# A change to a kernel

A Trainium2 kernel in Tile. Each change is traced through the code before it is run; then its result is given, and at the end why.

## The inputs

From the reference program:

~~~python
D_MODEL = 1024
BATCH = 1
SEQ = 2048
DEPTH = 1
CHUNK = 128
D_MIX = D_MODEL
GA_GROUPS = 4
GA_WIDTH = D_MIX // 4
GA_HEAD = GA_WIDTH // GA_GROUPS
MB_HEADS = 4
MB_WIDTH = 3 * D_MIX // 8
MB_HEAD = MB_WIDTH // MB_HEADS
MB_CONV = 4
SC_HEADS = 6
SC_WIDTH = D_MIX - GA_WIDTH - MB_WIDTH
SC_HEAD = SC_WIDTH // SC_HEADS
EPS = 1e-6
IN_SPLITS = (GA_WIDTH,) * 3 + (MB_WIDTH,) * 5 + (MB_HEADS,) * 2 + (SC_WIDTH,) * 4
D_IN = sum(IN_SPLITS)
kernel_name = "hybrid_gmlp_mlstm_stickbreaking_block"
_first_inputs = setup_inputs
_narrow_inputs = setup_inputs
~~~

The reference program's inputs, by name, type and shape:

~~~text
x: float32 [1, 2048, 1024]
c: float32 [1, 1024]
norm_g: float32 [1, 1024]
w_ada: float32 [1, 1024, 3072]
b_ada: float32 [1, 3072]
w_in: float32 [1, 1024, 4232]
ga_v_norm: float32 [1, 4, 64]
ga_ws: float32 [1, 4, 128, 128]
ga_bs: float32 [1, 4, 128]
mb_conv_w: float32 [1, 4, 768]
mb_conv_b: float32 [1, 768]
mb_b_i: float32 [1, 4]
mb_b_f: float32 [1, 4]
mb_h_norm: float32 [1, 4, 96]
sc_q_norm: float32 [1, 64]
sc_k_norm: float32 [1, 64]
w_out: float32 [1, 1024, 1024]
~~~

## The kernel

This version passes the check below.

~~~python
from contextlib import ExitStack, contextmanager
import concourse.bass as bass
import concourse.tile as tile
from concourse import mybir
from concourse.masks import make_identity
from concourse._compat import with_exitstack
F32 = mybir.dt.float32
F32R = mybir.dt.float32r
BF16 = mybir.dt.bfloat16
AF = mybir.ActivationFunctionType
ALU = mybir.AluOpType
AX = mybir.AxisListType
PSUM = bass.MemoryType.PSUM
DRAM = bass.MemoryType.DRAM
P = 128
SEQ = 2048
NT = SEQ // P
D = 1024
KT = D // P
EPS = 1e-6
BLOCKS = [5, 5, 6]
WMAX = 392
STK = -30
T5 = 6
OFF = dict(au=0, av=256, az=512, bq=768, bk=1152, bv=1536, bo=1920, bz=2304, bi=2688,
           cq=2696, ck=3080, cv=3464, cz=3848)
@with_exitstack
def hybrid_block_kernel(ctx: ExitStack, tc: tile.TileContext, x, c, norm_g, w_ada, b_ada, w_in,
                        ga_v_norm, ga_ws, ga_bs, mb_conv_w, mb_conv_b, mb_b_i, mb_b_f, mb_h_norm,
                        sc_q_norm, sc_k_norm, w_out, out):
    nc = tc.nc
    NBMAX = max(BLOCKS)
    HIGH = [-300]
    const = ctx.enter_context(tc.tile_pool(name="const", bufs=1))
    dram = ctx.enter_context(tc.tile_pool(name="scratch", bufs=1, space=DRAM))
    qkT_d = dram.tile([768, SEQ], F32, name="qkT_d")
    vb_d = dram.tile([SEQ, 4 * 97], F32, name="vb_d")
    gate_d = dram.tile([SEQ, 768], F32, name="gate_d")
    y_d = dram.tile([SEQ, 640], F32, name="y_d")
    ga_d = dram.tile([1, D], F32, name="ga_d")
    yb_d = dram.tile([P, 384], F32, name="yb_d")
    c_d = dram.tile([96, 4 * 97], F32, name="c_d")
    m_d = dram.tile([1, 64 * P], F32, name="m_d")
    k_d = [dram.tile([P, 2, SEQ], F32, name=f"k_d{p}") for p in range(3)]
    v_d = [dram.tile([P, NT, 2, P], F32, name=f"v_d{p}") for p in range(3)]
    ident = const.tile([P, P], F32, name="ident")
    make_identity(nc, ident)
    fold = const.tile([P, 64], F32, name="fold")
    nc.vector.tensor_tensor(fold, ident[:, 0:64], ident[:, 64:128], ALU.add)
    neghalf = const.tile([P, 16], F32, name="neghalf")
    nc.gpsimd.memset(neghalf, -0.5)
    ones_sq = const.tile([P, P], F32, name="ones_sq")
    nc.vector.memset(ones_sq, 1.0)
    ones_row = ones_sq[0:1, :]
    prm = const.tile([P, 36], F32, name="prm")
    wsT = const.tile([P, 4, P], F32, name="wsT")
    vn_bc = const.tile([P, 256], F32, name="vn_bc")
    hn_bc = const.tile([P, 384], F32, name="hn_bc")
    bif_bc = const.tile([P, 2, 4], F32, name="bif_bc")
    c_act = const.tile([P, KT], F32, name="c_act")
    hscale = const.tile([P, D], F32, name="hscale")
    hshift = const.tile([P, D], F32, name="hshift")
    halo = const.tile([P, 6, 3], F32, name="halo")
    nc.gpsimd.memset(halo, 0.0)
    gates = const.tile([P, 2, NT, 4], F32, name="gates")
    gT = const.tile([P, 64], F32, name="gT")
    ex = const.tile([P, 3, 64], F32, name="ex")
    decay = const.tile([P, 64], F32, name="decay")
    R_CW, R_CB, R_BS, R_GQ, R_GK = 0, 24, 30, 34, 35
    ps_ctx = ExitStack()
    pj_ctx = ExitStack()
    pproj = pj_ctx.enter_context(tc.tile_pool(name="pproj", bufs=3, space=PSUM, side="right"))
    pz = ps_ctx.enter_context(tc.tile_pool(name="pz", bufs=2, space=PSUM))
    pat = ps_ctx.enter_context(tc.tile_pool(name="pat", bufs=2, space=PSUM))
    pav = ps_ctx.enter_context(tc.tile_pool(name="pav", bufs=1, space=PSUM))
    lw = ExitStack()
    stg_p = lw.enter_context(tc.tile_pool(name="stg", bufs=2))
    wr_p = lw.enter_context(tc.tile_pool(name="wr", bufs=11))
    rs = ExitStack()
    rp = rs.enter_context(tc.tile_pool(name="rp", bufs=1, side="right"))
    stk = rs.enter_context(tc.tile_pool(name="stk", bufs=2, side="right"))
    tmp = rs.enter_context(tc.tile_pool(name="tmp", bufs=2, side="right"))
    Qst = rp.tile([P, NBMAX, 2, 2, P], F32R, name="Qst")
    @contextmanager
    def prio(off):
        p0 = tc.cur_priority
        tc.cur_priority = p0 + off
        yield
        tc.cur_priority = p0 + (tc.cur_priority - p0 - off)
    def flat(t):
        return t.rearrange("p a t -> p (a t)")
    def t512(name):
        return flat(tmp.tile([P, 4, P], F32, tag="t512", bufs=T5, name=name))
    xtiles = {}
    def load_x(i, j, halves=None):
        if halves is None:
            if j % 4 < 2:
                xt = tmp.tile([P, D], F32, tag="xt", name=f"xt{i}")
            else:
                xt = stk.tile([P, D], F32, tag="aT", bufs=3, name=f"xt{i}")
            nc.sync.dma_start(xt, x[0, i * P:(i + 1) * P, :])
            xtiles[i] = [[xt], None]
        else:
            for hh in range(2):
                nc.sync.dma_start(halves[hh], x[0, i * P:(i + 1) * P, hh * 512:(hh + 1) * 512])
            xtiles[i] = [halves, None]
    def rms_x(i):
        parts = xtiles[i][0]
        ssq = tmp.tile([P, 2], F32, tag="ssq", bufs=6, name=f"ssq{i}")
        for n, xp in enumerate(parts):
            junk = tmp.tile([P, D], BF16, tag="t512", bufs=T5, name=f"junk{i}_{n}")
            nc.scalar.activation(junk[:, :xp.shape[1]], xp, AF.Square, accum_out=ssq[:, n:n + 1])
        s0 = ssq[:, 0:1]
        if len(parts) == 2:
            nc.gpsimd.tensor_tensor(s0, s0, ssq[:, 1:2], ALU.add)
        nc.gpsimd.tensor_scalar(s0, s0, 1.0 / D, EPS, ALU.mult, ALU.add)
        nc.gpsimd.tensor_tensor(s0, s0, neghalf[:, 0:1], ALU.pow)
        xtiles[i][1] = s0
    def x_cols(i, c0, c1):
        parts = xtiles[i][0]
        return parts[0][:, c0:c1] if len(parts) == 1 else parts[c0 // 512][:, c0 % 512:(c1 - 1) % 512 + 1]
    def mod_x(i, c0, c1, eng=None):
        xc = x_cols(i, c0, c1)
        nc.vector.scalar_tensor_tensor(xc, xc, xtiles[i][1], hscale[:, c0:c1], ALU.mult, ALU.mult)
        (eng or nc.gpsimd).tensor_tensor(xc, xc, hshift[:, c0:c1], ALU.add)
    def vg_halves(i):
        return [tmp.tile([P, 2 * NBMAX * 64], F32, tag=tag, bufs=1, name=f"x{i}{tag}")[:, 0:512] for tag in ("va", "gu")]
    def get_x(i, j):
        load_x(i, j % 2)
        rms_x(i)
        for hh in range(len(xtiles[i][0])):
            w = D // len(xtiles[i][0])
            mod_x(i, hh * w, (hh + 1) * w)
    ntag = [0]
    split = {}
    def load_w(src, segs, kp):
        st = stg_p.tile([P, 2, WMAX], F32, tag="st", name=f"st{ntag[0]}_{kp}")
        o = 0
        for c0, w in segs:
            nc.sync.dma_start(st[:, :, o:o + w],
                              src[kp * 256:(kp + 1) * 256, c0:c0 + w].rearrange("(a p) f -> p a f", p=P))
            o += w
        return st
    def weights(src, segs, kps=range(KT // 2), staged=None):
        W = sum(w for _, w in segs)
        tiles = []
        key = segs[0][0]
        made = split.setdefault(key, {})
        for kp in kps:
            if kp * 2 in made:
                for k in (2 * kp, 2 * kp + 1):
                    wt = wr_p.tile([P, 2, WMAX], F32R, tag="wr", name=f"wr{ntag[0]}_{k}")
                    nc.sync.dma_start(wt[:, :, :W].bitcast(F32), made[k])
                    tiles.append(wt)
                continue
            st = staged[kp] if staged else load_w(src, segs, kp)
            for a in range(2):
                wt = wr_p.tile([P, 2, WMAX], F32R, tag="wr", name=f"wr{ntag[0]}_{kp}_{a}")
                nc.scalar.copy(wt[:, 0, :W], st[:, a, :W])
                (nc.vector if a == 0 else nc.gpsimd).tensor_tensor(
                    wt[:, 1, :W], st[:, a, :W], wt[:, 0, :W].bitcast(F32), ALU.subtract)
                made[2 * kp + a] = dram.tile([P, 2, W], F32, name=f"w_d{key}_{2 * kp + a}")
                nc.sync.dma_start(made[2 * kp + a], wt[:, :, :W].bitcast(F32))
                tiles.append(wt)
        ntag[0] += 1
        return tiles
    def c_segs(p):
        segs = [(OFF["cq"] + p * P, P), (OFF["ck"] + p * P, P), (OFF["cv"] + p * P, P)]
        return segs + [(OFF["bi"], 8)] if p == 0 else segs
    ht_p = lw.enter_context(tc.tile_pool(name="ht", bufs=1))
    hT = ht_p.tile([P, 2, KT, NBMAX * P], F32R, name="hT")
    wad_buf = [big[:, hh * 4:hh * 4 + 4, :] for big in
               [rp.tile([P, 8, 512], F32, tag=f"kv{n}", name=f"wad{n}") for n in range(2)] for hh in range(2)]
    rows = tmp.tile([36, P], F32, tag="t512", bufs=T5, name="rows")
    crow = tmp.tile([8, P], F32, tag="t512", bufs=T5, name="crow")
    brow = [stk.tile([P, 512], F32, tag="bb", bufs=4, name=f"brow{n}") for n in range(4)]
    for n in (2, 0, 3, 1):
        nc.gpsimd.memset(brow[n], 0.0)
    g_bc = [stk.tile([P, 512], F32, tag="be", bufs=3, name=f"g_bc{n}") for n in range(2)]
    def ada_load(half):
        for n, c0 in enumerate((1024 + 512 * half, 512 * half)):
            for hh in range(2):
                nc.sync.dma_start(wad_buf[2 * n + hh], w_ada[0, 512 * hh:512 * hh + 512, c0:c0 + 512]
                                  .rearrange("(k p) f -> p k f", p=P))
    def ada(half):
        cs = slice(half * 512, half * 512 + 512)
        for n, c0 in enumerate((1024 + 512 * half, 512 * half)):
            pa = flat(pat.tile([P, 4, P], F32, tag="at", name=f"pada{half}_{n}"))
            acc = brow[c0 // 512]
            w0, w1 = wad_buf[2 * n], wad_buf[2 * n + 1]
            for k in range(6):
                nc.vector.scalar_tensor_tensor(acc, (w0 if k < 4 else w1)[:, k % 4, :], c_act[:, k:k + 1], acc,
                                               ALU.mult, ALU.add)
            for k in (6, 7):
                nc.tensor.matmul(pa, lhsT=c_act[:, k:k + 1].to_broadcast([P, P]), rhs=w1[:, k % 4, :],
                                 start=k == 6, stop=False)
            nc.tensor.matmul(pa, lhsT=ones_sq, rhs=acc, start=False, stop=True)
            if n == 0:
                nc.vector.scalar_tensor_tensor(hscale[:, cs], pa, 1.0, g_bc[half], ALU.add, ALU.mult)
            else:
                nc.scalar.copy(hshift[:, cs], pa)
    nc.sync.dma_start(crow, c.rearrange("o (k p) -> (o k) p", p=P))
    for n in (2, 0, 3, 1):
        nc.sync.dma_start(brow[n][0:1, :], b_ada[:, n * 512:(n + 1) * 512])
    ada_load(0)
    for n in range(2):
        nc.sync.dma_start(g_bc[n], norm_g[:, n * 512:(n + 1) * 512].broadcast_to([P, 512]))
    nc.gpsimd.dma_start(rows[R_CW:R_CW + 24, :], mb_conv_w.rearrange("o t (m p) -> (o t m) p", p=P))
    nc.gpsimd.dma_start(rows[R_CB:R_CB + 6, :], mb_conv_b.rearrange("o (m p) -> (o m) p", p=P))
    nc.gpsimd.dma_start(rows[R_BS:R_BS + 4, :], ga_bs.rearrange("o g p -> (o g) p"))
    for r, gsrc in ((R_GQ, sc_q_norm), (R_GK, sc_k_norm)):
        for hh in range(2):
            nc.gpsimd.dma_start(rows[r:r + 1, hh * 64:(hh + 1) * 64], gsrc)
    pcr = pat.tile([P, 4, P], F32, tag="at", name="pcr")
    nc.tensor.transpose(pcr[:, 0, 0:8], crow, ident[0:8, 0:8])
    sg0 = tmp.tile([P, KT], F32, tag="sg", bufs=1, name="sg0")
    nc.scalar.activation(sg0, pcr[:, 0, 0:8], AF.Sigmoid)
    nc.vector.tensor_tensor(c_act, pcr[:, 0, 0:8], sg0, ALU.mult)
    NB0 = BLOCKS[0]
    staged = {}
    for j in range(NB0):
        halves = None
        if j == 4:
            halves = vg_halves(4)
        elif j == 5:
            halves = [t512(f"x5_{hh}") for hh in range(2)]
        load_x(j, j, halves)
        if j < 2:
            staged[j] = load_w(w_in[0], c_segs(0), j)
    ada(0)
    for j in range(NB0):
        rms_x(j)
        if j == 0:
            wt0 = weights(w_in[0], c_segs(0), range(0, 2), staged)
    ada_load(1)
    pr = pat.tile([P, 4, P], F32, tag="at", name="pr")
    nc.tensor.transpose(pr[:, 0, 0:36], rows, ident[0:36, 0:36])
    nc.vector.tensor_copy(prm, pr[:, 0, 0:36])
    nc.vector.tensor_scalar(prm[:, R_GQ:R_GQ + 1], prm[:, R_GQ:R_GQ + 1], 0.125, None, ALU.mult)
    for j in (2, 3):
        staged[j] = load_w(w_in[0], c_segs(0), j)
    def hT_half(i, j, hh):
        cols = slice(j * P, (j + 1) * P)
        ks = slice(hh * 4, hh * 4 + 4)
        pt = (pat.tile([P, 4, P], F32, tag="at", name=f"pt{i}_{hh}") if i < BLOCKS[0] else
              pproj.tile([P, 512], F32, tag="proj", name=f"pt{i}_{hh}").rearrange("p (k t) -> p k t", k=4))
        for k in range(4):
            kk = hh * 4 + k
            nc.tensor.transpose(pt[:, k, :], x_cols(i, kk * P, (kk + 1) * P), ident)
        nc.scalar.copy(hT[:, 0, ks, cols], pt)
        nc.vector.tensor_tensor(hT[:, 1, ks, cols], pt, hT[:, 0, ks, cols].bitcast(F32), ALU.subtract)
    def proj_tc(ps, wt, j, W, ks=range(KT)):
        cols = slice(j * P, (j + 1) * P)
        for k in ks:
            nc.tensor.matmul(ps, lhsT=hT[:, 0, k, cols], rhs=wt[k][:, 0, :W], start=k == 0, stop=False)
            nc.tensor.matmul(ps, lhsT=hT[:, 0, k, cols], rhs=wt[k][:, 1, :W], start=False, stop=False)
            nc.tensor.matmul(ps, lhsT=hT[:, 1, k, cols], rhs=wt[k][:, 0, :W], start=False, stop=k == KT - 1)
            yield 3 * W / 2.4
    def c_proj(b, t0, nb, p):
        segs = c_segs(p)
        W = sum(w for _, w in segs)
        if t0 > 0:
            T0 = t0 * P
            for s0 in range(0, T0, 512):
                s1 = min(s0 + 512, T0)
                nc.sync.dma_start(Kst[:, :, s0:s1].bitcast(F32), k_d[p][:, :, s0:s1])
                nc.sync.dma_start(Vst[:, s0 // P:s1 // P].bitcast(F32), v_d[p][:, s0 // P:s1 // P])
        with prio(HIGH[0]):
            wt = weights(w_in[0], segs)
        for j in range(nb):
            ps = pproj.tile([P, 512], F32, tag="proj", name=f"pc{p}_{t0 + j}")
            yield from proj_tc(ps[:, :W], wt, j, W)
            nxt = c_evac(b, t0, p, j, ps)
            next(nxt)
            if j > 0:
                run(prev)
            prev = nxt
        run(prev)
    def c_evac(b, t0, p, j, ps):
        i = t0 + j
        if p == 0:
            nc.vector.tensor_tensor(gates[:, :, i, :], ps[:, 384:392].rearrange("p (a h) -> p a h", a=2),
                                    bif_bc, ALU.add)
        sq = tmp.tile([P, 4, 64], F32, tag="sq", bufs=1, name=f"sq{p}_{i}")
        nc.scalar.activation(sq.rearrange("p a d -> p (a d)"), ps[:, 0:256], AF.Square)
        rr = tmp.tile([P, 4], F32, tag="rr", name=f"rr{p}_{i}")
        nc.vector.tensor_reduce(rr, sq, AX.X, ALU.add)
        nc.gpsimd.tensor_scalar(rr, rr, 1.0 / 64, EPS, ALU.mult, ALU.add)
        nc.gpsimd.tensor_tensor(rr, rr, neghalf[:, 0:4], ALU.pow)
        nc.scalar.copy(Vst[:, i, :, 0:64], ps[:, 256:384].rearrange("p (h d) -> p h d", h=2))
        nc.vector.tensor_tensor(Vst[:, i, :, 64:128], ps[:, 256:384].rearrange("p (h d) -> p h d", h=2),
                                Vst[:, i, :, 0:64].bitcast(F32), ALU.subtract)
        qk = tmp.tile([P, 4, 2, 64], F32, tag="t512", bufs=T5, name=f"qk{p}_{i}")
        nc.vector.tensor_tensor(qk, ps[:, 0:256].rearrange("p (a d) -> p a d", a=4).unsqueeze(2)
                                .to_broadcast([P, 4, 2, 64]),
                                rr.unsqueeze(2).unsqueeze(3).to_broadcast([P, 4, 2, 64]), ALU.mult)
        yield
        pt = pat.tile([P, 4, P], F32, tag="at", name=f"pq{p}_{i}")
        for a in range(4):
            nc.tensor.transpose(pt[:, a, :], qk[:, a].rearrange("p r d -> p (r d)"), ident)
        ks = Kst[:, :, i * P:(i + 1) * P]
        gq, gk = prm[:, R_GQ:R_GQ + 1], prm[:, R_GK:R_GK + 1]
        nc.scalar.activation(ks, pt[:, 2:4, :], AF.Copy, scale=gk)
        nc.scalar.activation(Qst[:, j, 0], pt[:, 0:2, :], AF.Copy, scale=gq)
        nc.vector.scalar_tensor_tensor(ks[64:128], pt[64:128, 2:4, :], gk[64:128], ks[64:128].bitcast(F32),
                                       ALU.mult, ALU.subtract)
        nc.vector.scalar_tensor_tensor(Qst[:, j, 1], pt[:, 0:2, :], gq, Qst[:, j, 0].bitcast(F32),
                                       ALU.mult, ALU.subtract)
        if b < len(BLOCKS) - 1:
            nc.sync.dma_start(k_d[p][:, :, i * P:(i + 1) * P], ks.bitcast(F32))
            nc.sync.dma_start(v_d[p][:, i], Vst[:, i].bitcast(F32))
    def stick(p, t0, nb):
        units = []
        for j in range(nb):
            for h in range(2):
                s1 = t0 + j + 1
                while s1 > 0:
                    s0 = (s1 - 1) // 4 * 4
                    units.append((t0 + j, j, h, s0, s1))
                    s1 = s0
        carry = {}
        acc = {}
        outs = {}
        st = {}
        st_count = []
        def front(u):
            i, j, h, s0, s1 = u
            w = (s1 - s0) * P
            nm = f"{p}_{i}_{h}_{s0}"
            z = pz.tile([P, 512], F32, tag="z", name=f"z{nm}")
            kk = Kst[:, h, s0 * P:s1 * P]
            nc.tensor.matmul(z[:, :w], lhsT=Qst[:, j, 0, h, :], rhs=kk, start=True, stop=False)
            nc.tensor.matmul(z[:, :w], lhsT=Qst[:, j, 1, h, :], rhs=kk, start=False, stop=True)
            bb = stk.tile([P, 513], F32, tag="bb", bufs=4, name=f"bb{nm}")
            be = stk.tile([P, 512], F32, tag="be", bufs=3, name=f"be{nm}")
            nc.gpsimd.memset(bb[:, w:w + 1], 1.0)
            nc.scalar.activation(bb[:, :w], z[:, :w], AF.Sigmoid, scale=-1.0)
            nc.scalar.activation(be[:, :w], z[:, :w], AF.Sigmoid)
            if s1 == i + 1:
                nc.gpsimd.affine_select(out=bb[:, w - P:w], in_=bb[:, w - P:w], pattern=[[-1, P]],
                                        compare_op=ALU.is_gt, fill=1.0, base=0, channel_multiplier=1)
                nc.gpsimd.affine_select(out=be[:, w - P:w], in_=be[:, w - P:w], pattern=[[-1, P]],
                                        compare_op=ALU.is_gt, fill=0.0, base=0, channel_multiplier=1)
            rev = bb[:, 0:w + 1][:, ::-1]
            nc.vector.tensor_tensor_scan(rev, rev, rev, carry.get((i, h), 1.0), ALU.mult, ALU.bypass)
            carry[i, h] = bb[:, 0:1]
            eng = nc.gpsimd if len(st_count) % 2 else nc.vector
            st_count.append(0)
            eng.tensor_tensor(be[:, :w], be[:, :w], bb[:, 1:w + 1], ALU.mult)
            st[u] = [be, None]
            return 2 * w / 2.4
        def middle(u):
            i, j, h, s0, s1 = u
            nm = f"{p}_{i}_{h}_{s0}"
            be = st[u][0]
            nb_ = s1 - s0
            at = pat.tile([P, 4, P], F32, tag="at", name=f"at{nm}")
            for s in range(nb_):
                nc.tensor.transpose(at[:, s, :], be[:, s * P:(s + 1) * P], ident)
            aT = stk.tile([P, 4, 2, P], F32R, tag="aT", bufs=3, name=f"aT{nm}")
            nc.scalar.copy(aT[:, :nb_, 0, :], at[:, :nb_, :])
            nc.vector.tensor_tensor(aT[:, :nb_, 1, :], at[:, :nb_, :], aT[:, :nb_, 0, :].bitcast(F32), ALU.subtract)
            st[u][1] = aT
            return nb_ * 109
        def back(u):
            i, j, h, s0, s1 = u
            aT = st.pop(u)[1]
            if s1 == i + 1:
                acc[i, h] = pav.tile([P, 4, P], F32, tag="av", name=f"av{p}_{i}_{h}")[:, 0:2, :]
            av = acc[i, h]
            nb_ = s1 - s0
            for s in range(nb_ - 1, -1, -1):
                nc.tensor.matmul(flat(av), lhsT=Vst[:, s0 + s, h, :], rhs=flat(aT[:, s]),
                                 start=(s0 + s == i), stop=(s0 + s == 0))
            if s0 == 0:
                t1 = stk.tile([P, P], F32, tag="avs", name=f"avs{p}_{i}_{h}")
                nc.scalar.copy(t1, av[:, 1, :])
                t2 = stk.tile([P, P], F32, tag="avt", name=f"avt{p}_{i}_{h}")
                nc.vector.tensor_tensor(t2, av[:, 0, :], t1, ALU.add)
                outs[i, h] = t2
            return nb_ * 109
        def fin(u):
            i, j, h, s0, s1 = u
            if s0 != 0 or h != 1:
                return 0
            py = flat(pat.tile([P, 4, P], F32, tag="at", name=f"py{p}_{i}"))
            for hh in range(2):
                nc.tensor.matmul(py[:, hh * 64:(hh + 1) * 64], lhsT=outs.pop((i, hh)), rhs=fold, start=True, stop=True)
            yc = stk.tile([P, P], F32, tag="yc", bufs=1, name=f"yc{p}_{i}")
            nc.scalar.copy(yc, py[:, 0:P])
            nc.sync.dma_start(y_d[i * P:(i + 1) * P, 256 + p * P:256 + (p + 1) * P], yc)
            return 430
        N = len(units)
        for n in range(N + 3):
            for lag, fn in ((0, front), (1, middle), (2, back), (3, fin)):
                if 0 <= n - lag < N:
                    yield fn(units[n - lag])
    def stick_cost(t0, nb):
        return sum(2 * ((i + 1) * (2 * P / 2.4 + 218) + 215) for i in range(t0, t0 + nb))
    def bqk_proj(t0, nb, half):
        with prio(HIGH[0]):
            wt = weights(w_in[0], [(OFF["bq"] + half * 384, 384)])
        n = nb * P // 2
        for mm in range(3):
            m = half * 3 + mm
            for q in range(2):
                ps = pproj.tile([P, 512], F32, tag="proj", name=f"pb{m}_{t0}_{q}")
                mc = slice(mm * P, (mm + 1) * P)
                tcs = slice(q * n, (q + 1) * n)
                for k in range(KT):
                    nc.tensor.matmul(ps[:, :n], lhsT=wt[k][:, 0, mc], rhs=hT[:, 0, k, tcs], start=k == 0, stop=False)
                    nc.tensor.matmul(ps[:, :n], lhsT=wt[k][:, 0, mc], rhs=hT[:, 1, k, tcs], start=False, stop=False)
                    nc.tensor.matmul(ps[:, :n], lhsT=wt[k][:, 1, mc], rhs=hT[:, 0, k, tcs], start=False,
                                     stop=k == KT - 1)
                    yield 3 * n / 2.4
                xb = tmp.tile([P, 64 * NBMAX + 3], F32, tag="xb", name=f"xb{m}_{t0}_{q}")
                nc.gpsimd.tensor_copy(xb[:, 0:3], halo[:, m, :])
                nc.scalar.copy(xb[:, 3:3 + n], ps[:, :n])
                nc.gpsimd.tensor_copy(halo[:, m, :], xb[:, n:n + 3])
                acc = t512(f"acc{m}_{t0}_{q}")
                nc.scalar.activation(acc[:, :n], ps[:, :n], AF.Identity, scale=prm[:, R_CW + 18 + m:R_CW + 19 + m],
                                     bias=prm[:, R_CB + m:R_CB + m + 1])
                for tap in range(3):
                    cw = prm[:, R_CW + tap * 6 + m:R_CW + tap * 6 + m + 1]
                    nc.vector.scalar_tensor_tensor(acc[:, :n], xb[:, tap:tap + n], cw, acc[:, :n], ALU.mult, ALU.add)
                sg = t512(f"sgc{m}_{t0}_{q}")
                nc.scalar.activation(sg[:, :n], acc[:, :n], AF.Sigmoid)
                nc.vector.scalar_tensor_tensor(acc[:, :n], acc[:, :n], 1.0 if m < 3 else 96.0 ** -0.5, sg[:, :n],
                                               ALU.mult, ALU.mult)
                nc.sync.dma_start(qkT_d[m * P:(m + 1) * P, t0 * P + q * n:t0 * P + (q + 1) * n], acc[:, :n])
    def bv_proj(t0, nb):
        with prio(HIGH[0]):
            wt = weights(w_in[0], [(OFF["bv"], 384)])
        for j in range(nb):
            i = t0 + j
            ps = pproj.tile([P, 512], F32, tag="proj", name=f"pv{i}")
            yield from proj_tc(ps[:, :384], wt, j, 384)
            vb = t512(f"vb{i}")
            vv = vb[:, 0:388].rearrange("p (h e) -> p h e", h=4)
            nc.gpsimd.memset(vv[:, :, 96:97], 1.0)
            nc.scalar.copy(vv[:, :, 0:96], ps[:, :384].rearrange("p (h e) -> p h e", h=4))
            nc.sync.dma_start(vb_d[i * P:(i + 1) * P, :], vb[:, 0:388])
    def bg_proj(t0, nb, half):
        c0 = half * 192
        with prio(HIGH[0]):
            wt = weights(w_in[0], [(OFF["bo"] + c0, 192), (OFF["bz"] + c0, 192)])
        for j in range(nb):
            i = t0 + j
            ps = pproj.tile([P, 512], F32, tag="proj", name=f"pg{half}_{i}")
            yield from proj_tc(ps[:, :384], wt, j, 384)
            sg = t512(f"sgg{half}_{i}")
            nc.scalar.activation(sg[:, 0:384], ps[:, 0:384], AF.Sigmoid)
            g = t512(f"gg{half}_{i}")
            nc.vector.tensor_tensor(g[:, 0:192], ps[:, 192:384], sg[:, 192:384], ALU.mult)
            nc.gpsimd.tensor_tensor(sg[:, 0:192], sg[:, 0:192], hn_bc[:, c0:c0 + 192], ALU.mult)
            nc.gpsimd.tensor_tensor(g[:, 0:192], g[:, 0:192], sg[:, 0:192], ALU.mult)
            nc.sync.dma_start(gate_d[i * P:(i + 1) * P, c0:c0 + 192], g[:, 0:192])
    def cz_proj(t0, nb):
        with prio(HIGH[0]):
            wt = weights(w_in[0], [(OFF["cz"], 384)])
        for j in range(nb):
            i = t0 + j
            ps = pproj.tile([P, 512], F32, tag="proj", name=f"pcz{i}")
            yield from proj_tc(ps[:, :384], wt, j, 384)
            sg = t512(f"sgz{i}")
            nc.scalar.activation(sg[:, 0:384], ps[:, 0:384], AF.Sigmoid)
            nc.vector.tensor_tensor(sg[:, 0:384], ps[:, 0:384], sg[:, 0:384], ALU.mult)
            nc.sync.dma_start(gate_d[i * P:(i + 1) * P, 384:768], sg[:, 0:384])
    def a_proj(t0, nb, p):
        with prio(HIGH[0]):
            wt = weights(w_in[0], [(OFF["au"] + p * P, P), (OFF["av"] + p * P, P), (OFF["az"] + p * P, P)])
        va = tmp.tile([P, 2, NBMAX, 64], F32, tag="va", bufs=1, name=f"va{p}_{t0}")
        gu = tmp.tile([P, 2, NBMAX, 64], F32, tag="gu", bufs=1, name=f"gu{p}_{t0}")
        for j in range(nb):
            i = t0 + j
            ps = pproj.tile([P, 512], F32, tag="proj", name=f"pa{p}_{i}")
            yield from proj_tc(ps[:, :384], wt, j, 384)
            t1 = t512(f"ta{p}_{i}")
            t2 = t512(f"tb{p}_{i}")
            nc.scalar.activation(t1[:, 0:256], ps[:, 0:256], AF.Square)
            nc.vector.tensor_scalar(t1[:, 0:256], t1[:, 0:256], 0.044715, 1.0, ALU.mult, ALU.add)
            nc.vector.tensor_tensor(t1[:, 0:256], ps[:, 0:256], t1[:, 0:256], ALU.mult)
            nc.scalar.activation(t1[:, 0:256], t1[:, 0:256], AF.Sigmoid, scale=1.5957691216057308)
            nc.scalar.activation(t1[:, 256:384], ps[:, 256:384], AF.Sigmoid)
            nc.vector.tensor_tensor(t2[:, 0:384], ps[:, 0:384], t1[:, 0:384], ALU.mult)
            nc.gpsimd.tensor_tensor(gu[:, :, j, :], t2[:, 0:128].rearrange("p (g d) -> p g d", g=2),
                                    t2[:, 256:384].rearrange("p (g d) -> p g d", g=2), ALU.mult)
            nc.scalar.activation(t1[:, 0:128], t2[:, 128:256], AF.Square)
            rr = tmp.tile([P, 2], F32, tag="rra", name=f"rra{p}_{i}")
            nc.vector.tensor_reduce(rr, t1[:, 0:128].rearrange("p (g d) -> p g d", g=2), AX.X, ALU.add)
            nc.gpsimd.tensor_scalar(rr, rr, 1.0 / 64, EPS, ALU.mult, ALU.add)
            nc.gpsimd.tensor_tensor(rr, rr, neghalf[:, 0:2], ALU.pow)
            for g in range(2):
                nc.vector.scalar_tensor_tensor(va[:, g, j, :], t2[:, 128 + g * 64:192 + g * 64], rr[:, g:g + 1],
                                               vn_bc[:, p * P + g * 64:p * P + g * 64 + 64], ALU.mult, ALU.mult)
        for g in range(2):
            n = nb * 64
            psp = flat(pat.tile([P, 4, P], F32, tag="at", name=f"psp{p}_{t0}_{g}"))
            nc.tensor.matmul(psp[:, :n], lhsT=wsT[:, 2 * p + g, :], rhs=va[:, g, 0:nb, :].rearrange("p j d -> p (j d)"),
                             start=True, stop=True)
            bs = prm[:, R_BS + 2 * p + g:R_BS + 2 * p + g + 1]
            gg = gu[:, g, 0:nb, :].rearrange("p j d -> p (j d)")
            nc.vector.scalar_tensor_tensor(gg, psp[:, :n], bs, gg, ALU.add, ALU.mult)
            c0 = (2 * p + g) * 64
            nc.sync.dma_start(y_d[t0 * P:(t0 + nb) * P, c0:c0 + 64].rearrange("(j p) d -> p j d", p=P),
                              gu[:, g, 0:nb, :])
    def gating():
        big = tmp.tile([P, D], F32, tag="xt", name="g_all")
        slot = [0]
        def t_(tag, shape=None):
            if shape is not None:
                return tmp.tile(shape, F32, tag=tag, bufs=1, name=tag)
            slot[0] += 1
            return big[0:64, (slot[0] - 1) * P:slot[0] * P]
        pg = flat(pat.tile([P, 4, P], F32, tag="at", name="pgate"))
        nc.tensor.transpose(pg[0:64, 0:128], gates[:, 0].rearrange("p i h -> p (i h)"), ident)
        nc.tensor.transpose(pg[0:64, 128:256], gates[:, 1].rearrange("p i h -> p (i h)"), ident)
        iT, fT = t_("g_i"), t_("g_f")
        nc.vector.tensor_copy(iT, pg[0:64, 0:128])
        nc.vector.tensor_copy(fT, pg[0:64, 128:256])
        e, u, r = t_("g_e"), t_("g_u"), t_("g_r")
        nc.scalar.activation(e, fT, AF.Abs)
        nc.scalar.activation(e, e, AF.Exp, scale=-1.0)
        nc.vector.tensor_scalar(u, e, 1.0, None, ALU.add)
        nc.vector.tensor_scalar(r, u, -1.0, None, ALU.add)
        nc.vector.tensor_tensor(e, e, r, ALU.subtract)
        nc.vector.reciprocal(r, u)
        nc.vector.tensor_tensor(e, e, r, ALU.mult)
        nc.scalar.activation(u, u, AF.Ln)
        nc.vector.tensor_tensor(u, u, e, ALU.add)
        nc.vector.scalar_tensor_tensor(fT, fT, 0.0, u, ALU.min, ALU.subtract)
        bc_, g, cg = t_("g_b"), t_("g_g"), t_("g_c")
        nc.vector.tensor_tensor_scan(bc_, fT, fT, 0.0, ALU.add, ALU.bypass)
        nc.vector.tensor_tensor(g, iT, bc_, ALU.subtract)
        nc.vector.tensor_tensor_scan(cg, g, g, -3.0e38, ALU.max, ALU.bypass)
        yield 0
        pr2 = flat(pat.tile([P, 4, P], F32, tag="at", name="pgrow"))
        nc.tensor.transpose(pr2[0:1, 0:64], bc_[:, 127:128], ident[0:64, 0:64])
        nc.tensor.transpose(pr2[0:1, 64:128], cg[:, 127:128], ident[0:64, 0:64])
        row = t512("g_row")[0:1, 0:320].rearrange("p (a r) -> p a r", a=5)
        nc.vector.tensor_copy(row[:, 0:2, :].rearrange("p a r -> p (a r)"), pr2[0:1, 0:128])
        for h in range(4):
            nc.vector.tensor_tensor_scan(row[:, 2, h::4], row[:, 1, h::4], row[:, 0, h::4], 0.0, ALU.max, ALU.add)
        nc.vector.memset(row[:, 3, 0:4], 0.0)
        nc.vector.tensor_copy(row[:, 3, 4:64], row[:, 2, 0:60])
        nc.vector.tensor_tensor(row[:, 4, :], row[:, 3, :], row[:, 1, :], ALU.max)
        nc.vector.tensor_tensor(row[:, 2, :], row[:, 3, :], row[:, 4, :], ALU.subtract)
        nc.scalar.activation(row[:, 2, :], row[:, 2, :], AF.Exp)
        yield 0
        pc = flat(pat.tile([P, 4, P], F32, tag="at", name="pgcol"))
        nc.tensor.matmul(pc[0:64, 0:1], lhsT=row[:, 3, :], rhs=ones_row[:, 0:1], start=True, stop=True)
        nc.tensor.matmul(pc[0:64, 1:2], lhsT=row[:, 4, :], rhs=ones_row[:, 0:1], start=True, stop=True)
        nc.tensor.matmul(pc[:, 64:128], lhsT=ones_row, rhs=row[:, 2, :], start=True, stop=True)
        col = t_("g_col", [64, 2])
        nc.vector.tensor_copy(col, pc[0:64, 0:2])
        nc.vector.tensor_copy(decay, pc[:, 64:128])
        M, wi, fl, ws = cg, iT, fT, u
        nc.vector.tensor_scalar(M, cg, col[:, 0:1], None, ALU.max)
        nc.sync.dma_start(m_d.rearrange("o (r t) -> (o r) t", t=P), M)
        nc.vector.tensor_scalar(wi, M, col[:, 0:1], -1.0, ALU.subtract, ALU.mult)
        nc.vector.scalar_tensor_tensor(fl, bc_, -1.0, M, ALU.mult, ALU.subtract)
        nc.vector.tensor_scalar(ws, g, col[:, 1:2], None, ALU.subtract)
        yield 0
        pe = flat(pat.tile([P, 4, P], F32, tag="at", name="pgex"))
        for n, a in enumerate((g, wi, fl, ws)):
            nc.tensor.transpose(pe[:, n * 64:(n + 1) * 64], a, ident[0:64, 0:64])
        nc.vector.tensor_copy(gT, pe[:, 0:64])
        nc.scalar.activation(ex.rearrange("p a r -> p (a r)"), pe[:, 64:256], AF.Exp)
    def bc4(ap, n):
        return ap.unsqueeze(2).to_broadcast([ap.shape[0], 4, n])
    def intra_weights(i, wT):
        nc.sync.dma_start(wT.rearrange("p h t -> p (h t)"), m_d[:, i * 512:(i + 1) * 512].broadcast_to([P, 512]))
        nc.gpsimd.affine_select(out=wT, in_=wT, pattern=[[0, 4], [1, P]], compare_op=ALU.is_ge,
                                fill=1.0e30, base=0, channel_multiplier=-1)
        for h in range(4):
            nc.scalar.activation(wT[:, h, :], wT[:, h, :], AF.Exp, scale=-1.0, bias=gT[:, 4 * i + h:4 * i + h + 1])
    def scores(s, qk2, pT, wT):
        for h in range(4):
            nc.tensor.matmul(s[:, h, :], lhsT=qk2[:, 4 + h, :], rhs=qk2[:, h, :], start=True, stop=True)
        nc.vector.tensor_tensor(pT, s, wT, ALU.mult)
    def weighted_k(i, kps, qk2, kw):
        for h in range(4):
            nc.tensor.transpose(kps[:, h, 0:96], qk2[:, 4 + h, :], ident[0:96, 0:96])
        nc.vector.tensor_tensor(kw, kps[:, :, 0:96], bc4(ex[:, 2, 4 * i:4 * i + 4], 96), ALU.mult)
    def normed(i, nd, sm, hh, sq, ss, g, dst):
        nc.vector.scalar_tensor_tensor(sm, nd[:, :, 96], -1.0, ex[:, 1, 4 * i:4 * i + 4], ALU.mult, ALU.max)
        nc.vector.tensor_tensor(sm, sm, nd[:, :, 96], ALU.max)
        nc.vector.reciprocal(sm, sm)
        nc.vector.tensor_tensor(hh, nd[:, :, 0:96], bc4(sm, 96), ALU.mult)
        nc.scalar.activation(sq, hh, AF.Square)
        nc.vector.tensor_reduce(ss, sq, AX.X, ALU.add)
        nc.gpsimd.tensor_scalar(ss, ss, 1.0 / 96, EPS, ALU.mult, ALU.add)
        nc.gpsimd.tensor_tensor(ss, ss, neghalf[:, 0:4], ALU.pow)
        nc.vector.tensor_tensor(hh, hh, bc4(ss, 96), ALU.mult)
        nc.gpsimd.tensor_tensor(dst, hh.rearrange("p h e -> p (h e)"), g, ALU.mult)
    def first_chunk():
        big = [tmp.tile([P, D], F32, tag="xt", name=f"m0_{n}") for n in range(2)]
        vg = [tmp.tile([P, 2 * NBMAX * 64], F32, tag=tag, bufs=1, name=f"m0{tag}") for tag in ("va", "gu")]
        qk2 = big[0][0:96, :].rearrange("p (a t) -> p a t", a=8)
        wT = big[1][:, 0:512].rearrange("p (h t) -> p h t", h=4)
        pT = big[1][:, 512:1024].rearrange("p (h t) -> p h t", h=4)
        vb = vg[0][:, 0:388].rearrange("p (h e) -> p h e", h=4)
        kw = vg[1][:, 0:384].rearrange("p (h e) -> p h e", h=4)
        nc.sync.dma_start(qk2, qkT_d[:, 0:P].rearrange("(a d) t -> d a t", d=96))
        nc.sync.dma_start(vb.rearrange("p h e -> p (h e)"), vb_d[0:P, :])
        nc.sync.dma_start(vg[1][:, 384:768], gate_d[0:P, 0:384])
        intra_weights(0, wT)
        yield 0
        def at(name):
            return pat.tile([P, 4, P], F32, tag="at", name=name)
        scores(at("m0s"), qk2, pT, wT)
        yield 0
        weighted_k(0, at("m0k"), qk2, kw)
        yield 0
        nps = at("m0n")
        for h in range(4):
            nc.tensor.matmul(nps[:, h, 0:97], lhsT=pT[:, h, :], rhs=vb[:, h, :], start=True, stop=True)
        nd = t512("m0nd")[:, 0:388].rearrange("p (h e) -> p h e", h=4)
        nc.vector.tensor_copy(nd, nps[:, :, 0:97])
        yield 0
        cps = at("m0c")
        for h in range(4):
            nc.tensor.matmul(cps[0:96, h, 0:97], lhsT=kw[:, h, :], rhs=vb[:, h, :], start=True, stop=True)
        C0 = t512("m0C")[0:96, 0:388]
        nc.vector.tensor_copy(C0.rearrange("p (h e) -> p h e", h=4), cps[0:96, :, 0:97])
        nc.sync.dma_start(c_d, C0)
        yield 0
        hh = big[1][:, 0:384].rearrange("p (h e) -> p h e", h=4)
        sq = big[1][:, 512:896].rearrange("p (h e) -> p h e", h=4)
        sm = tmp.tile([P, 2, 4], F32, tag="m0sm", bufs=1, name="m0sm")
        yb = vg[0][:, 0:384]
        normed(0, nd, sm[:, 0, :], hh, sq, sm[:, 1, :], vg[1][:, 384:768], yb)
        nc.sync.dma_start(yb_d, yb)
    def gate_gemv():
        acc = tmp.tile([P, D], F32, tag="xt", name="gacc")
        for n in range(2):
            cs = slice(n * 512, (n + 1) * 512)
            for k in range(KT):
                st = stg_p.tile([P, 2, WMAX], F32, tag="st", name=f"stgate{n}_{k}").rearrange("p a f -> p (a f)")
                nc.sync.dma_start(st[:, 0:512], w_ada[0, k * P:(k + 1) * P, 2048 + n * 512:2560 + n * 512])
                if k == 0:
                    nc.vector.tensor_scalar(acc[:, cs], st[:, 0:512], c_act[:, 0:1], None, ALU.mult)
                else:
                    nc.vector.scalar_tensor_tensor(acc[:, cs], st[:, 0:512], c_act[:, k:k + 1], acc[:, cs],
                                                   ALU.mult, ALU.add)
                yield 0
            pg = pproj.tile([P, 512], F32, tag="proj", name=f"pgt{n}")
            nc.tensor.matmul(pg[0:1, :], lhsT=ones_sq[:, 0:1], rhs=acc[:, cs], start=True, stop=True)
            gr = t512(f"gate{n}")
            nc.sync.dma_start(gr[0:1, :], b_ada[:, 2048 + n * 512:2560 + n * 512])
            nc.vector.tensor_tensor(gr[0:1, :], pg[0:1, :], gr[0:1, :], ALU.add)
            nc.sync.dma_start(ga_d[:, cs], gr[0:1, :])
            yield 860
    def run(g):
        for _ in g:
            pass
    def chain(*gens):
        for g in gens:
            yield from g
    def mix(a, n, g):
        for m, c in enumerate(a):
            yield c
            if m % n == n - 1:
                yield next(g, 0)
        yield from g
    def interleave(main, main_cost, side, side_cost):
        done = 0.0
        used = 0.0
        while True:
            with prio(STK):
                c = next(main, None)
            if c is None:
                break
            done += c
            while side is not None and used < done / main_cost * side_cost:
                c2 = next(side, None)
                if c2 is None:
                    side = None
                    break
                used += c2
        if side is not None:
            run(side)
    W0 = sum(w for _, w in c_segs(0))
    ps0 = []
    def mod_half(j, hh):
        mod_x(j, hh * 512, hh * 512 + 512, nc.vector if j % 2 == 0 else None)
        hT_half(j, j, hh)
    mod_half(0, 0)
    for j in range(NB0):
        if j + 1 < NB0:
            mod_half(j + 1, 0)
        if j < 3:
            ps = pproj.tile([P, 512], F32, tag="proj", name=f"pc0_{j}")
        elif j < 5:
            ps = pz.tile([P, 512], F32, tag="z", name=f"pc0_{j}")
        else:
            ps = flat(pav.tile([P, 4, P], F32, tag="av", name=f"pc0_{j}"))
        ps0.append(ps)
        run(proj_tc(ps[:, :W0], wt0, j, W0, range(0, 4)))
    ada(1)
    wt0 += weights(w_in[0], c_segs(0), range(2, 4), staged)
    nc.sync.dma_start(vn_bc, ga_v_norm.rearrange("o g d -> o (g d)").broadcast_to([P, 256]))
    nc.sync.dma_start(hn_bc, mb_h_norm.rearrange("o g d -> o (g d)").broadcast_to([P, 384]))
    nc.sync.dma_start(bif_bc[:, 0, :], mb_b_i.broadcast_to([P, 4]))
    nc.sync.dma_start(bif_bc[:, 1, :], mb_b_f.broadcast_to([P, 4]))
    wsl = tmp.tile([P, 4, P], F32, tag="t512", bufs=T5, name="wsl")
    nc.sync.dma_start(wsl, ga_ws[0].rearrange("g t s -> t g s"))
    pw = pat.tile([P, 4, P], F32, tag="at", name="pw")
    for g in range(4):
        nc.tensor.transpose(pw[:, g, :], wsl[:, g, :], ident)
    nc.vector.tensor_copy(wsT, pw)
    nc.gpsimd.affine_select(out=wsT, in_=wsT, pattern=[[0, 4], [1, P]], compare_op=ALU.is_ge,
                            fill=0.0, base=0, channel_multiplier=-1)
    Kst = rp.tile([P, 2, SEQ], F32R, tag="kv0", name="Kst")
    Vst = rp.tile([P, NT, 2, P], F32R, tag="kv1", name="Vst")
    mod_half(0, 1)
    ev = []
    for j in range(NB0):
        if j + 1 < NB0:
            mod_half(j + 1, 1)
        run(proj_tc(ps0[j][:, :W0], wt0, j, W0, range(4, 8)))
        ev.append(c_evac(0, 0, 0, j, ps0[j]))
        next(ev[j])
        if j > 0:
            run(ev[j - 1])
    run(ev[-1])
    t0 = 0
    for b, nb in enumerate(BLOCKS):
        last = b == len(BLOCKS) - 1
        chunk = nb * KT * 3 * 384 / 2.4
        HIGH[0] = 0 if b == 0 else -4000
        fillers = [
            (chain(bqk_proj(t0, nb, 0), bqk_proj(t0, nb, 1), bg_proj(t0, nb, 0)), 3),
            (chain(bg_proj(t0, nb, 1), cz_proj(t0, nb), a_proj(t0, nb, 0)), 3),
            (a_proj(t0, nb, 1), 1),
        ]
        if b == 1:
            fillers[0] = (mix(fillers[0][0], 8, gate_gemv()), 3)
        if last:
            fillers[0] = (mix(fillers[0][0], 36, gating()), 3)
            fillers[1] = (mix(fillers[1][0], 14, first_chunk()), 3)
        for p in range(3):
            if p > 0:
                run(c_proj(b, t0, nb, p))
            if b == 0 and p == 0:
                HIGH[0] = -400
            if p == 2 and not last:
                get_x(t0 + nb, 0)
                get_x(t0 + nb + 1, 1)
            interleave(stick(p, t0, nb), stick_cost(t0, nb), fillers[p][0], fillers[p][1] * chunk)
        tail = bv_proj(t0, nb)
        if last:
            run(tail)
        else:
            t1, n1 = t0 + nb, BLOCKS[b + 1]
            for m, _ in enumerate(chain(tail, c_proj(b + 1, t1, n1, 0))):
                j = m // KT - 1
                if 0 <= j < n1 and m % KT in (1, 5):
                    if m % KT == 1 and j + 2 < n1:
                        get_x(t1 + j + 2, j + 2)
                    hT_half(t1 + j, j, m % KT // 4)
        t0 += nb
    rs.close()
    lw.close()
    ps_ctx.close()
    pj_ctx.close()
    ld = ctx.enter_context(tc.tile_pool(name="ld", bufs=2))
    wk = ctx.enter_context(tc.tile_pool(name="wk", bufs=2, side="right"))
    wo_p = ctx.enter_context(tc.tile_pool(name="wo", bufs=1, side="right"))
    psS = ctx.enter_context(tc.tile_pool(name="psS", bufs=1, space=PSUM, side="right"))
    psN = ctx.enter_context(tc.tile_pool(name="psN", bufs=1, space=PSUM, side="right"))
    psK = ctx.enter_context(tc.tile_pool(name="psK", bufs=1, space=PSUM, side="right"))
    wo = [wo_p.tile([P, 2, D], F32R, tag=f"wo{k}", name=f"wo{k}") for k in range(KT)]
    wst = [ld.tile([P, 2, D], F32, tag=f"wst{kp}", bufs=1, name=f"wst{kp}") for kp in range(KT // 2)]
    def split_wo(k, n):
        cs = slice(n * 512, (n + 1) * 512)
        src = wst[k // 2][:, k % 2, cs]
        nc.scalar.copy(wo[k][:, 0, cs], src)
        (nc.gpsimd if k % 2 else nc.vector).tensor_tensor(wo[k][:, 1, cs], src, wo[k][:, 0, cs].bitcast(F32),
                                                          ALU.subtract)
    nds = {}
    loaded = {}
    yTs = {}
    def load(i):
        rws = slice(i * P, (i + 1) * P)
        qk2 = vb = None
        if i > 0:
            qk2 = ld.tile([96, 8, P], F32, tag="qk2", name=f"qk2_{i}")
            nc.sync.dma_start(qk2, qkT_d[:, rws].rearrange("(a d) t -> d a t", d=96))
            vb = ld.tile([P, 4, 97], F32, tag="vb", name=f"vbl{i}")
            nc.sync.dma_start(vb.rearrange("p h e -> p (h e)"), vb_d[rws, :])
        gt = ld.tile([P, 768], F32, tag="gt", name=f"gt{i}")
        if i == 0:
            nc.sync.dma_start(gt[:, 384:768], gate_d[rws, 384:768])
        else:
            nc.sync.dma_start(gt, gate_d[rws, :])
        y = ld.tile([P, D], F32, tag="y", name=f"y{i}")
        nc.sync.dma_start(y[:, 0:256], y_d[rws, 0:256])
        if i == 0:
            nc.sync.dma_start(y[:, 256:640], yb_d)
        nc.sync.dma_start(y[:, 640:1024], y_d[rws, 256:640])
        xt = ld.tile([P, D], F32, tag="x", name=f"xo{i}")
        nc.sync.dma_start(xt, x[0, rws, :])
        loaded[i] = qk2, vb, gt, y, xt
    def mlstm(i):
        qk2, vb = loaded[i][0:2]
        Cp = CT[0]
        wT = wk.tile([P, 4, P], F32, tag="wT", name=f"wT{i}")
        intra_weights(i, wT)
        pT = wk.tile([P, 4, P], F32, tag="pT", bufs=1, name=f"pT{i}")
        scores(psS.tile([P, 4, P], F32, tag="s", name=f"s{i}"), qk2, pT, wT)
        yield
        if i < NT - 1:
            kw = wk.tile([P, 4, 96], F32, tag="kw", bufs=1, name=f"kw{i}")
            weighted_k(i, psK.tile([P, 4, P], F32, tag="k", name=f"k{i}"), qk2, kw)
            yield
        ips = psI.tile([P, 4, P], F32, tag="i", name=f"i{i}")
        for h in range(4):
            nc.tensor.matmul(ips[:, h, 0:97], lhsT=qk2[:, h, :], rhs=Cp[:, h, :], start=True, stop=True)
        nd = wk.tile([P, 4, 97], F32, tag="nd", name=f"nd{i}")
        nc.vector.tensor_tensor(nd, ips[:, :, 0:97], bc4(ex[:, 0, 4 * i:4 * i + 4], 97), ALU.mult)
        yield
        nps = psN.tile([P, 4, P], F32, tag="n", name=f"n{i}")
        for h in range(4):
            nc.tensor.matmul(nps[:, h, 0:97], lhsT=pT[:, h, :], rhs=vb[:, h, :], start=True, stop=True)
        nc.vector.tensor_tensor(nd, nps[:, :, 0:97], nd, ALU.add)
        nds[i] = nd
        if i < NT - 1:
            yield
            cps = psK.tile([P, 4, P], F32, tag="k", name=f"c{i}")
            for h in range(4):
                nc.tensor.matmul(cps[0:96, h, 0:97], lhsT=kw[:, h, :], rhs=vb[:, h, :], start=True, stop=True)
            Cn = wk.tile([96, 4, 97], F32, tag="C", name=f"C{i}")
            nc.gpsimd.tensor_tensor(Cn, Cp, bc4(decay[0:96, 4 * i:4 * i + 4], 97), ALU.mult)
            nc.vector.tensor_tensor(Cn, cps[0:96, :, 0:97], Cn, ALU.add)
            CT[0] = Cn
    def mixed(i):
        gt, y, xt = loaded[i][2:]
        nc.gpsimd.tensor_tensor(y[:, 640:1024], y[:, 640:1024], gt[:, 384:768], ALU.mult)
        if i > 0:
            hh = wkb.tile([P, 4, 96], F32, tag="hh", name=f"hh{i}")
            sq = wkb.tile([P, 4, 96], F32, tag="sq", name=f"sqo{i}")
            sm = wkb.tile([P, 2, 4], F32, tag="sm", name=f"sm{i}")
            normed(i, nds.pop(i), sm[:, 0, :], hh, sq, sm[:, 1, :], gt[:, 0:384], y[:, 256:640])
    def turned(i):
        y = loaded[i][3]
        yT = wkb.tile([P, 2, KT, P], F32R, tag="yT", name=f"yT{i}")
        yTs[i] = yT
        for hf in (0, 1):
            pt = psT.tile([P, 4, P], F32, tag="t", name=f"pty{i}_{hf}")
            for k in range(4):
                kk = hf * 4 + k
                nc.tensor.transpose(pt[:, k, :], y[:, kk * P:(kk + 1) * P], ident)
            nc.scalar.copy(yT[:, 0, hf * 4:hf * 4 + 4, :], pt)
            nc.vector.tensor_tensor(yT[:, 1, hf * 4:hf * 4 + 4, :], pt, yT[:, 0, hf * 4:hf * 4 + 4, :].bitcast(F32),
                                    ALU.subtract)
            yield
    def out_proj(i, ns=range(2)):
        yT, xt = yTs[i], loaded[i][4]
        for n in ns:
            cs = slice(n * 512, (n + 1) * 512)
            po = psO.tile([P, 512], F32, tag="o", name=f"po{i}_{n}")
            for k in range(KT):
                nc.tensor.matmul(po, lhsT=yT[:, 0, k, :], rhs=wo[k][:, 0, cs], start=k == 0, stop=False)
                nc.tensor.matmul(po, lhsT=yT[:, 0, k, :], rhs=wo[k][:, 1, cs], start=False, stop=False)
                nc.tensor.matmul(po, lhsT=yT[:, 1, k, :], rhs=wo[k][:, 0, cs], start=False, stop=k == KT - 1)
                if k == KT - 1:
                    o = wkb.tile([P, 512], F32, tag="o", name=f"o{i}_{n}")
                    parts = 1 if i < NT - 1 or n == 0 else 2
                    for q in range(parts):
                        w = 512 // parts
                        oc = slice(q * w, (q + 1) * w)
                        gc = slice(n * 512 + q * w, n * 512 + (q + 1) * w)
                        nc.vector.tensor_tensor(o[:, oc], po[:, oc], gate_bc[:, gc], ALU.mult)
                        (nc.gpsimd if i < NT - 1 else nc.vector).tensor_tensor(o[:, oc], o[:, oc], xt[:, gc], ALU.add)
                        nc.sync.dma_start(out[0, i * P:(i + 1) * P, gc], o[:, oc])
                yield
    def chunk_ahead(i):
        yield from mlstm(i)
        mixed(i)
        yield
        yield from turned(i)
    def weave(main, side, at):
        for m, _ in enumerate(main):
            if m in at:
                next(side, None)
        run(side)
    for kp in range(KT // 2):
        if kp == 1:
            load(0)
        nc.sync.dma_start(wst[kp], w_out[0, kp * 256:(kp + 1) * 256, :].rearrange("(a p) f -> p a f", p=P))
    load(1)
    C0 = wk.tile([96, 4, 97], F32, tag="C", name="C0")
    nc.sync.dma_start(C0.rearrange("p h e -> p (h e)"), c_d)
    CT = [C0]
    wkb = ctx.enter_context(tc.tile_pool(name="wkb", bufs=2, side="right"))
    psO = ctx.enter_context(tc.tile_pool(name="psO", bufs=2, space=PSUM))
    psT = ctx.enter_context(tc.tile_pool(name="psT", bufs=2, space=PSUM))
    psI = ctx.enter_context(tc.tile_pool(name="psI", bufs=1, space=PSUM))
    mixed(0)
    run(turned(0))
    for k in range(KT):
        split_wo(k, 0)
    gate_bc = wkb.tile([P, D], F32, tag="gate", bufs=1, name="gate_bc")
    nc.sync.dma_start(gate_bc, ga_d.broadcast_to([P, D]))
    run(out_proj(0, [0]))
    for k in range(KT):
        split_wo(k, 1)
    ahead = chunk_ahead(1)
    for _ in range(6):
        next(ahead)
    run(out_proj(0, [1]))
    run(ahead)
    for i in range(1, NT):
        if i + 1 < NT:
            load(i + 1)
            weave(out_proj(i), chunk_ahead(i + 1), (0, 2, 4, 6, 8, 10, 13, 15))
        else:
            run(out_proj(i))
_INS = ["x", "c", "norm_g", "w_ada", "b_ada", "w_in", "ga_v_norm", "ga_ws", "ga_bs", "mb_conv_w", "mb_conv_b",
        "mb_b_i", "mb_b_f", "mb_h_norm", "sc_q_norm", "sc_k_norm", "w_out"]
_OUTS = [((1, 2048, 1024), "float32")]
def kernel(**inputs):
    import numpy as _np
    import concourse.bacc as _bacc
    import concourse.tile as _tile
    from concourse import mybir as _mybir
    from concourse.bass_utils import run_bass_kernel_spmd as _run
    nc = _bacc.Bacc("TRN2", target_bir_lowering=False, num_devices=1)
    arrays, args = {}, []
    for name in _INS:
        a = _np.ascontiguousarray(inputs[name])
        arrays[f"in_{name}_dram"] = a
        args.append(nc.dram_tensor(f"in_{name}_dram", a.shape, _mybir.dt.from_np(a.dtype), kind="ExternalInput").ap())
    for i, (shape, dtype) in enumerate(_OUTS):
        dt = _mybir.dt.from_np(_np.dtype(dtype))
        args.append(nc.dram_tensor(f"out_{i}_dram", shape, dt, kind="ExternalOutput").ap())
    with _tile.TileContext(nc, schedule_with_timeline_sim=True) as tc:
        hybrid_block_kernel(tc, *args)
    r = _run(nc, [arrays], core_ids=[0])
    return r.results[0]["out_0_dram"]
~~~

## The check

Each version is built for the chip and then run in the instruction-level simulator with its race detector on. The run must end, and the outputs must be finite and agree with the reference within bounds. A version can fail by a data race, a semaphore race, a deadlock, NaN or inf, wrong values, a read of memory that it has not written, or a refusal by the build. The simulator fills memory that was never written with NaN and refuses most reads of bytes that still belong to an earlier tile. Tile gives a tile its slot at its first write; tiles of one tag take their slots in the order in which the code first writes them, while other ready work may be reordered; a deadlock over slots is found when the kernel is built.

## Change 1, to the kernel above

~~~diff
--- before.py
+++ after.py
@@ -739,6 +739,7 @@
         if last:
             fillers[0] = (mix(fillers[0][0], 36, gating()), 3)
             fillers[1] = (mix(fillers[1][0], 14, first_chunk()), 3)
+            fillers[2] = (chain(fillers[2][0], bv_proj(t0, nb)), 2)
         for p in range(3):
             if p > 0:
                 run(c_proj(b, t0, nb, p))
@@ -748,10 +749,8 @@
                 get_x(t0 + nb, 0)
                 get_x(t0 + nb + 1, 1)
             interleave(stick(p, t0, nb), stick_cost(t0, nb), fillers[p][0], fillers[p][1] * chunk)
-        tail = bv_proj(t0, nb)
-        if last:
-            run(tail)
-        else:
+        if not last:
+            tail = bv_proj(t0, nb)
             t1, n1 = t0 + nb, BLOCKS[b + 1]
             for m, _ in enumerate(chain(tail, c_proj(b + 1, t1, n1, 0))):
                 j = m // KT - 1
~~~

### Trace

1. Hunks, in order.
 - In the `if last:` block, `fillers[2]` becomes `(chain(fillers[2][0], bv_proj(t0, nb)), 2)`. It touches tags `wr`, `proj`, `t512`, the reads of `hT`, and DRAM `vb_d`.
 - `tail = bv_proj(t0, nb)` and `if last: run(tail)` go away. The call now sits under `if not last:`, for b = 0 and 1 only.

2. Is `bv_proj` run exactly once per block?
 - b=0 (t0=0, nb=5) and b=1 (t0=5, nb=5) keep `chain(tail, c_proj(b + 1, ...))`, with `tail` bound just above it.
 - b=2 (t0=10, nb=6): `chain` receives a generator whose arguments are bound at the call, so the later `t0 += nb` cannot alter them.
 - `interleave` ends with `if side is not None: run(side)`, so a side not drained during the stick is drained afterwards. If it ends early, `side = None`.
 - Rows 1280..2047 of `vb_d` are therefore written once. No row is lost.

3. Cost accounting: chunk = 6*8*3*384/2.4 = 23040. `a_proj` yields 48 times 480 = 23040 and `bv_proj` the same, together 46080 = 2*chunk, which matches the new factor 2. This number steers pacing only.

4. Is `hT` still the last block's when `bv_proj` reads it?
 - It reads `hT[:, 0, k, cols]` for j=0..5.
 - Writers of `hT` are in `hT_half`, called only in the prologue and in the not-last loop. `get_x` at p == 2 is guarded by `not last`.
 - Nothing overwrites columns 0..767 during b=2. The read holds the same values as before the move.

5. Slots of `wr` (11 buffers). Does the second weight set collide with live ones?
 - Order at p=2: `run(c_proj(b, t0, nb, 2))` writes 8 tiles and finishes; then `a_proj(.., 1)` writes 8; then, only once it is exhausted, `bv_proj` writes 8.
 - The first 3 of the bv set can take free slots. The others wait for the `a_proj` tiles, whose last readers are the j=5 matmuls, all traced earlier. Those matmuls need nothing from the bv set.
 - `stick` never uses `wr`. Raising the loads by HIGH = -4000 does not change the first-write order within the tag. No slot cycle appears.

6. Who wrote the split weights? Key `OFF["bv"]` = 1536 was filled by `made[2 * kp + a] = dram.tile(...)` plus its DMA in block 0. At b=2, `if kp * 2 in made` loads all 8 with W = 384. The key and width agree with the first use, so the load reads written bytes.

7. `t512` (6 buffers): `a_proj` holds `ta`, `tb` per j. `bv_proj` holds one `vb`, released after its DMA to `vb_d`. `stick` uses `bb`, `be`, `aT`, `avs`, `avt`, `yc`, none of them in `t512`. `gating` and `first_chunk` sit in fillers 0 and 1, each drained before p=2. No tile is held while a seventh is requested.

8. PSUM: 3 `proj` + 2 `z` + 2 `at` + 1 `av` = 8 banks, unchanged. `bv_proj` writes `ps[:, :384]` in its own `proj` tile; the stick's groups are in `z`, `at`, `av`. Could the interleaved `start=True` disturb another accumulation? The Trainium skill's PSUM page says a first matmul clears bits over its own 2 KiB bank by quadrants. Each live tile has its own bank, and within one `proj` tile the 24 matmuls start once at k=0. The open `av` group is untouched.

9. Generator and priority: in `bv_proj`, `with prio(HIGH[0])` encloses only `weights`, with no yield inside. In `interleave`, `prio(STK)` encloses only `next(main, None)`. The saved priorities never nest across a suspension. That question closes at `wt = weights(w_in[0], [(OFF["bv"], 384)])`.

10. Is `vb_d` read before its new writes?
 - `first_chunk` reads rows 0..127, written at b=0 and disjoint from rows 1280 on.
 - `load(i)` reads `vb_d[rws, :]` after the loop in program order, so the tracked DRAM dependency orders it behind the stores. Moving the stores earlier only lengthens that distance.
 - The ones column (`vv[:, :, 96:97]`) is still set by the memset before the DMA of 388 columns.

11. Pool closing: `rs.close()`, `lw.close()` and the PSUM closes follow the whole loop. The final traced work is now stick or side remainder rather than `run(tail)`. Phase 2 first writes (`wst`, `psS`, `psT`) reuse bytes of pools whose accessors are all traced earlier. All stick work, including `fin` at lag 3, ends because `interleave` runs `main` to None. Sizes are unchanged, so no space sum changes.

12. Forecast: the arithmetic of `bv_proj` is unchanged and only its place moves. The riskiest new access is the second `wr` set loaded while the stick is in progress; the sequential `yield from g` in `chain` closes it, since the earlier set's readers all precede it. A pass is expected, with residual doubt about scheduling.

Verdict before the run: it passes the check (chance of passing: 93 in 100).

### Result

The version passed the check. It also gave the right result on a Trainium2 chip.

## Why change 1 passed

A near version deadlocked:

~~~text
DeadlockException: Deadlock detected!
Tile wr27_3_10779 (needed by I-10780, InstDMACopy from kernel.py::153) is waiting for a slot of tag 'wr' of pool 'wr' (bufs=11); all of that tag's slots are held by wr26_0_10380, wr26_1_10382, wr26_2_10384, wr26_3_10386, wr26_4_10388, wr26_5_10390, wr26_6_10392, wr26_7_10394, wr27_0_10773, wr27_1_10775, wr27_2_10777.
Tile m0_1_11468 (needed by I-11474, InstDMACopy from kernel.py::572) is waiting for a slot of tag 'xt' of pool 'tmp' (bufs=2); all of that tag's slots are held by g_all_9517, m0_0_11467.
[cut]
~~~

From that version to this one:

~~~diff
--- before.py
+++ after.py
@@ -664,5 +664,5 @@
                 yield next(g, 0)
         yield from g
-    def interleave(main, main_cost, side, side_cost, more=False):
+    def interleave(main, main_cost, side, side_cost):
         done = 0.0
         used = 0.0
@@ -679,5 +679,5 @@
                     break
                 used += c2
-        if side is not None and not more:
+        if side is not None:
             run(side)
     W0 = sum(w for _, w in c_segs(0))
@@ -738,8 +738,7 @@
             fillers[0] = (mix(fillers[0][0], 8, gate_gemv()), 3)
         if last:
-            side = chain(mix(chain(bqk_proj(t0, nb, 0), bqk_proj(t0, nb, 1), bg_proj(t0, nb, 0)), 36, gating()),
-                         mix(chain(bg_proj(t0, nb, 1), cz_proj(t0, nb), a_proj(t0, nb, 0)), 14, first_chunk()),
-                         a_proj(t0, nb, 1), bv_proj(t0, nb))
-            fillers = [(side, 8 / 3)] * 3
+            fillers[0] = (mix(fillers[0][0], 36, gating()), 3)
+            fillers[1] = (mix(fillers[1][0], 14, first_chunk()), 3)
+            fillers[2] = (chain(fillers[2][0], bv_proj(t0, nb)), 2)
         for p in range(3):
             if p > 0:
@@ -750,5 +749,5 @@
                 get_x(t0 + nb, 0)
                 get_x(t0 + nb + 1, 1)
-            interleave(stick(p, t0, nb), stick_cost(t0, nb), fillers[p][0], fillers[p][1] * chunk, last and p < 2)
+            interleave(stick(p, t0, nb), stick_cost(t0, nb), fillers[p][0], fillers[p][1] * chunk)
         if not last:
             tail = bv_proj(t0, nb)
~~~

The easiest break was a projection left suspended while holding its eight `wr` tiles. The rule comes from the task's Tile rule and the message: tiles of one tag get slots in first-write order, and a slot frees only after its readers.

In block 2 each filler is drained by `if side is not None: run(side)` before the next `run(c_proj(b, t0, nb, p))`. The added `bv_proj` is chained after `a_proj`, so the `a_proj` readers precede the bv loads. Nothing later needs `wr` until the pool closes.

The near version skipped that drain for `last and p < 2` and paced one shared side at 8/3 chunk. The two `bqk_proj` calls cost 2 chunks, so the first stick stops inside `bg_proj(t0, nb, 0)`. Counting `ntag`, that set is `wr26` and the next `c_proj` is `wr27`. The message shows 8 `wr26` tiles plus 3 `wr27` tiles filling 11 slots, with `wr27_3` waiting.

Releasing `wr26` needs bg matmuls traced after all of `c_proj`. Their next `proj` tiles queue behind the `c_proj` ones, which need `wr27_3`; this last link is likely, as the message is cut. The `xt` wait on `m0_1` stands in the same message; its link to the `wr` wait is not printed.

The trace in hindsight. The forecast was right. Step 5 decided it: at p=2 `c_proj` finishes, then `a_proj`, then `bv_proj`, with every earlier `wr` reader traced first. Step 2 supplied the drain through `run(side)`, and step 7 noted that fillers 0 and 1 are drained before p=2. The recounts hold: 48 times 480 is 23040, two of them are 46080, the banks sum to 8, and 24 matmuls form one group. The result settles the scheduling doubt left in step 12. Step 5 did not spell out that the drain also protects the `c_proj` calls between fillers.

To carry over. When a projection generator is moved into an interleaved side stream, check that it is drained before other code requests a full set from the same tag. Here two sets of 8 do not fit in 11 `wr` slots.
